# A change to a kernel

A Trainium2 kernel in Tile. Each change is traced through the code before it is run; then its result is given, and at the end why.

## The inputs

From the reference program:

~~~python
D_MODEL = 1024
BATCH = 1
SEQ = 4096
DEPTH = 1
DEC_BATCH = 1
DEC_SEQ = 1024
PAST_LEN = 128
N_MEM = 256
HEAD_DIM = 64
D_HY = 384
N_ATT_HEADS = 6
D_ATT = N_ATT_HEADS * HEAD_DIM
N_MEM_HEADS = 4
D_MEM = N_MEM_HEADS * HEAD_DIM
D_MIX = D_HY + D_ATT + D_MEM
D_IN = 3 * D_HY + 3 * D_ATT + D_MEM + D_MIX
FILTER_BANDS = 16
FILTER_EMB = 1 + 2 * FILTER_BANDS
FILTER_HIDDEN = 64
DECAY_TARGET = 1e-2
FAST_DECAY_PCT = 0.3
SLOW_DECAY_PCT = 1.5
DILATED_CONFIGS = ((128, 1), (512, 4), (2048, 16))
N_BUCKETS = 32
MAX_DISTANCE = 1024
RMS_EPS = 1e-6
NEG_INF = -1e30
kernel_name = 'hymba_hyena_dilated_memxattn_encoder'
_drawn_inputs = setup_inputs
def setup_inputs(seed: int = 0) -> dict:
    key = jax.random.key(seed)
    ks = jax.random.split(key, 24)
    f32 = jnp.float32
    nrm = lambda k, shape, s: jax.random.normal(k, shape, f32) * s
    gain = lambda k, shape: 1.0 + 0.02 * jax.random.normal(k, shape, f32)
    return {
        'x_prompt': jax.random.normal(ks[0], (BATCH, SEQ, D_MODEL), f32),
        'x_sample': jax.random.normal(ks[1], (DEC_BATCH, DEC_SEQ, D_MODEL), f32),
        'mem_prompt': jax.random.normal(ks[2], (BATCH, N_MEM, D_MODEL), f32),
        'mem_sample': jax.random.normal(ks[3], (DEC_BATCH, N_MEM, D_MODEL), f32),
        'norm_in': gain(ks[4], (DEPTH, D_MODEL)),
        'w_in': nrm(ks[5], (DEPTH, D_MODEL, D_IN), D_MODEL ** -0.5),
        'hy_conv_w': nrm(ks[6], (DEPTH, 3, 3 * D_HY), 3 ** -0.5),
        'hy_conv_b': nrm(ks[7], (DEPTH, 3 * D_HY), 0.02),
        'hy_filt_w1': nrm(ks[8], (DEPTH, FILTER_EMB, FILTER_HIDDEN), FILTER_EMB ** -0.5),
        'hy_filt_b1': nrm(ks[9], (DEPTH, FILTER_HIDDEN), 0.02),
        'hy_filt_freq': gain(ks[10], (DEPTH, FILTER_HIDDEN)),
        'hy_filt_w2': nrm(ks[11], (DEPTH, FILTER_HIDDEN, FILTER_HIDDEN), FILTER_HIDDEN ** -0.5),
        'hy_filt_b2': nrm(ks[12], (DEPTH, FILTER_HIDDEN), 0.02),
        'hy_filt_w3': nrm(ks[13], (DEPTH, FILTER_HIDDEN, 2 * D_HY), FILTER_HIDDEN ** -0.5),
        'hy_skip': nrm(ks[14], (DEPTH, D_HY), 1.0),
        'att_q_norm': gain(ks[15], (DEPTH, HEAD_DIM)),
        'att_k_norm': gain(ks[16], (DEPTH, HEAD_DIM)),
        'mem_norm': gain(ks[17], (DEPTH, D_MODEL)),
        'w_mem_kv': nrm(ks[18], (DEPTH, D_MODEL, 2 * D_MEM), D_MODEL ** -0.5),
        'mem_q_norm': gain(ks[19], (DEPTH, HEAD_DIM)),
        'mem_k_norm': gain(ks[20], (DEPTH, HEAD_DIM)),
        'w_out': nrm(ks[21], (DEPTH, D_MIX, D_MODEL), D_MIX ** -0.5),
        'rel_bias': nrm(ks[22], (N_BUCKETS, N_ATT_HEADS), 0.1),
    }
def setup_inputs(seed=0):
    import zlib
    import numpy as np
    out = dict(_drawn_inputs(seed))
    spreads = {}
    factors = {'norm_in': 3.165,
     'hy_conv_b': 3.739,
     'hy_filt_b1': 4.713,
     'hy_filt_freq': 6.913,
     'hy_filt_b2': 4.14,
     'att_q_norm': 49.01,
     'att_k_norm': 38.614,
     'mem_norm': 21.779,
     'mem_q_norm': 22.235,
     'mem_k_norm': 22.53,
     'rel_bias': 64.0}
    for name, (base, spread) in spreads.items():
        noise = np.random.default_rng([zlib.crc32(name.encode()), seed]).standard_normal(out[name].shape)
        drawn = base * np.exp(spread * noise) if base else spread * noise
        out[name] = __import__('jax').numpy.asarray(drawn.astype(out[name].dtype))
    for name, factor in factors.items():
        out[name] = (out[name] * factor).astype(out[name].dtype)
    return out
~~~

## The kernel

This version passes the check below. Parts that the changes do not touch are left out, as marked.

~~~python
import math
from contextlib import ExitStack
import numpy as np
import concourse.bass as bass
import concourse.tile as tile
from concourse import mybir
from concourse._compat import with_exitstack
from concourse.bass_isa import ReduceOp
from concourse.masks import make_identity
F32 = mybir.dt.float32
F32R = mybir.dt.float32r
F16 = mybir.dt.float16
I32 = mybir.dt.int32
AF = mybir.ActivationFunctionType
ALU = mybir.AluOpType
AX = mybir.AxisListType
PSUM = bass.MemoryType.PSUM
DRAM = bass.MemoryType.DRAM
P = 128
DM = 1024
KC = DM // P
DH = 384
H = 6
HM = 4
E = 64
NMEM = 256
EPS = 1e-6
NEG = -1e30
CONFIGS = ((128, 1), (512, 4), (2048, 16))
C_QH, C_QL, C_MQ, C_K = 0, 768, 1152, 1664
ROW = C_K + 768
E1 = E + 1
VH = H * E1
VW = VH + DH
YW = VH + H
N1 = 128
TWO_PI = 2.0 * math.pi
MAGIC = 12582912.0
def _split16(a):
    a = np.asarray(a, np.float64)
    hi = a.astype(np.float16)
    lo = (a - hi.astype(np.float64)).astype(np.float16)
    return hi, lo
def shape_constants(L):
    f32 = np.float32
    N = 2 * L
    NB = N // N1
# ... lines 48 to 59 left out
    def w_of(k1):
        ph = -TWO_PI * ((np.outer(n2, k2) / NB) % 1.0 + ((n2[:, None] * k1) % N) / N)
        return np.cos(ph), np.sin(ph)
    def real_of(k1):
        wr, wi = w_of(k1)
        return np.block([[wr, wi], [-wi, wr]]), np.block([[wr.T, -wi.T], [wi.T, wr.T]]) * 0.5
    q = P // (2 * NB)
    G = -(-K1 // q)
# ... lines 68 to 94 left out
def common_constants():
# ... lines 96 to 108 left out
    c["delta"] = np.ascontiguousarray(np.tile(np.abs(lin)[None, :], (P, 1)))
# ... lines 110 to 120 left out
    c["mask"] = np.tile(np.where(np.abs(rel) <= 64, 0.0, NEG).astype(np.float32)[None], (H, 1))
# ... lines 122 to 124 left out
IDLE_F, K_F, C_FFN = 50000, 2.6, 1800
K_C, IDLE_1, IDLE_2, IDLE_3, IDLE_M = 1.35, (34000, 28000), (9000, 16000), 18000, 60000
K_A, IDLE_A, GATE_IDLE = 0.77, 35000, 15000
LAG_I, WS_BUFS = 7, 6
MIX, K_Q = 0.3, 0.77
AHEAD = 2
GP = 6000000
PREP_AT = 0, 2, 4, 6
def weave(tc, *streams):
    live = [[g, 0.0, p] for g, p in streams]
    while live:
        s = min(live, key=lambda v: v[1])
        tc.cur_priority = s[2]
        try:
            s[1] += next(s[0])
        except StopIteration:
            live.remove(s)
        s[2] = tc.cur_priority
def scaled(gen, k):
    for cost in gen:
        yield cost * (k() if callable(k) else k)
def pipe(n, *stages):
    for t in range(n + max(lag for lag, _ in stages)):
        for lag, stage in stages:
            if 0 <= t - lag < n:
                yield from stage(t - lag)
class Layer:
    def __init__(self, ctx, tc, x, out, seqs):
        self.tc, self.nc = tc, tc.nc
        self.x, self.out, self.seqs = x, out, seqs
        self.const = ctx.enter_context(tc.tile_pool(name="const", bufs=1))
        self.dram = ctx.enter_context(tc.tile_pool(name="dram", bufs=1, space=DRAM))
        self.hts, self.rows, self.vrows = {}, {}, {}
        self.yc, self.ym, self.gt = {}, {}, {}
        self.s_d, self.x0_d, self.as_d, self.bs, self.cv = {}, {}, {}, {}, {}
        self.kmT, self.vm, self.rn = {}, {}, {}
    def ld(self, out, in_):
        self.nc.sync.dma_start(out=out, in_=in_)
    def st(self, out, in_):
        self.nc.sync.dma_start(out=out, in_=in_)
    def rsqrt(self, pool, v, n, tag):
        nc = self.nc
        y = pool.tile([P, n], F32, tag=tag + "y", name="rs_y")
        t = pool.tile([P, n], F32, tag=tag + "t", name="rs_t")
        nc.vector.reciprocal(t, v)
        nc.scalar.activation(out=y, in_=t, func=AF.Sqrt)
        nc.vector.tensor_tensor(out=t, in0=y, in1=y, op=ALU.mult)
        nc.vector.scalar_tensor_tensor(out=t, in0=t, scalar=-0.5, in1=v, op0=ALU.mult, op1=ALU.mult)
        nc.vector.scalar_tensor_tensor(out=y, in0=t, scalar=1.5, in1=y, op0=ALU.add, op1=ALU.mult)
        return y
    def pow2(self, out, m):
        self.nc.vector.tensor_single_scalar(
            out=out.bitcast(I32), in_=m.bitcast(I32), scalar=0x7F800000, op=ALU.bitwise_and
        )
    def wsplit(self, pool, parts, S, gain=None, tag="ws", bufs=3):
        nc = self.nc
        n = len(parts)
        ws = []
        a = pool.tile([P, 4, 4], F32, tag=tag + "a", name="wsa", bufs=2)
        for j, (src, _, _) in enumerate(parts):
            w = pool.tile([P, KC, P], F32, tag=tag, name="ws", bufs=bufs)
            self.ld(w, src)
            if gain is not None:
                nc.gpsimd.tensor_tensor(out=w, in0=w, in1=gain.unsqueeze(2).to_broadcast([P, KC, P]), op=ALU.mult)
            nc.vector.tensor_reduce(
                out=a[:, 0, j:j + 1], in_=w, axis=AX.XY, op=ALU.max, apply_absolute_value=True
            )
            ws.append(w)
        nc.gpsimd.partition_all_reduce(a[:, 1, :n], a[:, 0, :n], P, ReduceOp.max)
        nc.vector.tensor_scalar_max(a[:, 1, :n], a[:, 1, :n], 1e-30)
        self.pow2(a[:, 2, :n], a[:, 1, :n])
        nc.vector.tensor_scalar_mul(S, a[:, 2, :n], 1.0 / 16.0)
        nc.vector.reciprocal(a[:, 3, :n], S)
        for j, (_, dhi, dlo) in enumerate(parts):
            w = ws[j]
            nc.scalar.activation(out=dhi, in_=w, func=AF.Identity, scale=a[:, 3, j:j + 1])
            for k in range(0, KC, 4):
                nc.vector.scalar_tensor_tensor(
                    out=dlo[:, k:k + 4], in0=w[:, k:k + 4], scalar=a[:, 3, j:j + 1], in1=dhi[:, k:k + 4],
                    op0=ALU.mult, op1=ALU.subtract,
                )
    def wparts(self, src, cols, dst):
        return [
            (src[:, c:c + P].rearrange("(k p) n -> p k n", p=P), dst[:, :, 0, d * P:(d + 1) * P],
             dst[:, :, 1, d * P:(d + 1) * P])
            for d, c in cols
        ]
    def mm3(self, out, lh, ll, rh, rl, n, pick_l, pick_r, cols=512):
        nc = self.nc
        for k in range(n):
            nc.tensor.matmul(out, pick_l(lh, k), pick_r(rh, k), start=(k == 0), stop=False)
            nc.tensor.matmul(out, pick_l(lh, k), pick_r(rl, k), start=False, stop=False)
            nc.tensor.matmul(out, pick_l(ll, k), pick_r(rh, k), start=False, stop=(k == n - 1))
            yield 3 * 0.425 * cols
    def setup(self):
        nc, c, x = self.nc, self.const, self.x
        self.ident = c.tile([P, P], F32, name="ident")
        make_identity(nc, self.ident)
        self.ident16 = c.tile([P, P], F16, name="ident16")
        nc.vector.tensor_copy(self.ident16, self.ident)
        self.ones = c.tile([P, P], F32, name="ones")
        nc.vector.memset(self.ones, 1.0)
        self.g_in = c.tile([P, KC], F32, name="g_in")
        self.ld(self.g_in, x["norm_in"][0].rearrange("(k p) -> p k", p=P))
        self.cinv = {}
        for i, (off, L) in enumerate(self.seqs):
            self.kmT[i] = c.tile([P, 2 * HM, NMEM], F16, name=f"kmT{i}")
            self.vm[i] = c.tile([P, 2, HM * E1 + HM * E], F16, name=f"vm{i}")
            self.rows[i] = self.dram.tile([L, ROW], F16, name=f"rows{i}")
            self.vrows[i] = self.dram.tile([L, VW], F16, name=f"vrows{i}")
            self.s_d[i] = self.dram.tile([3, P, L], F32, name=f"s_d{i}")
            self.x0_d[i] = self.dram.tile([3, P, L], F32, name=f"x0_d{i}")
            self.cv[i] = self.dram.tile([3, P, L], F32, name=f"cv{i}")
            NB = 2 * L // N1
            G = -(-65 // (P // (2 * NB)))
            self.as_d[i] = self.dram.tile([P, NB, 768], F16, name=f"as_d{i}")
            self.as_d[i, "k"] = self.dram.tile([P, NB, 768], F16, name=f"as_k{i}")
            self.bs[i] = self.dram.tile([P, G, 768], F16, name=f"bs{i}")
            self.yc[i] = [self.dram.tile([L, YW], F32, name=f"yc{i}_{j}") for j in range(3)]
            self.ym[i] = self.dram.tile([L, 256], F32, name=f"ym{i}")
            self.gt[i] = [self.dram.tile([P, KC, 512], F32, name=f"gt{i}_{b}") for b in range(L // 512)]
            for b in range(L // 512):
                self.hts[i, b] = self.dram.tile([P, 4, 16, P], F16, name=f"hts{i}_{b}")
    def setup_late(self):
        nc, c, x = self.nc, self.const, self.x
        self.g_mem = c.tile([P, KC], F32, name="g_mem")
        self.ld(self.g_mem, x["mem_norm"][0].rearrange("(k p) -> p k", p=P))
        self.S_v = c.tile([P, H], F32, name="S_v")
        self.S_mem = c.tile([P, 4], F32, name="S_mem")
        gains = c.tile([P, 4, E], F32, name="gains")
        for i, nm in enumerate(("att_q_norm", "att_k_norm", "mem_q_norm", "mem_k_norm")):
            self.ld(gains[:, i], x[nm][0].partition_broadcast(P))
        self.gk = c.tile([P, 2, E], F32, name="gk")
        nc.vector.tensor_tensor(out=self.gk, in0=gains[:, 0:4:2], in1=gains[:, 1:4:2], op=ALU.mult)
        a = c.tile([P, 2, 4], F32, name="gsc")
        for i in range(2):
            nc.vector.tensor_reduce(
                out=a[:, i, 0:1], in_=self.gk[:, i], axis=AX.X, op=ALU.max, apply_absolute_value=True
            )
        nc.vector.tensor_scalar_max(a[:, :, 0:1], a[:, :, 0:1], 1e-30)
        self.pow2(a[:, :, 1:2], a[:, :, 0:1])
        nc.vector.reciprocal(a[:, :, 2:3], a[:, :, 1:2])
        for i in range(2):
            nc.vector.tensor_scalar_mul(self.gk[:, i], self.gk[:, i], a[:, i, 2:3])
        self.lsc = c.tile([P, 2, 3], F32, name="lsc")
        nc.vector.tensor_scalar_mul(self.lsc[:, :, 0:1], a[:, :, 1:2], E ** -0.5)
        nc.vector.tensor_scalar_mul(self.lsc[:, :, 1:2], a[:, :, 2:3], E ** 0.5)
        nc.vector.tensor_scalar_mul(self.lsc[:, :, 2:3], a[:, :, 1:2], -(E ** -0.5))
        self.dft = c.tile([P, 4, P], F16, name="dft")
        self.ld(self.dft, x["dft"].rearrange("p (a b) -> p a b", a=4))
        for i in range(len(self.seqs)):
            self.cinv[i] = c.tile([P, 2, 64], F16, name=f"cinv{i}")
            self.ld(self.cinv[i], x[f"cinv{i}"].rearrange("p (a b) -> p a b", a=2))
    def norm_rows(self, pool, srcs, batch):
        nc = self.nc
        xts = []
        for src in srcs:
            xts.append(pool.tile([P, DM], F32, tag="xt", name="xt", bufs=4))
            self.ld(xts[-1], src)
        for t0 in range(0, len(srcs), batch):
            v = pool.tile([P, batch], F32, tag=f"nv{batch}", name="nv", bufs=2)
            xns = []
            for t in range(batch):
                xn = pool.tile([P, DM], F32, tag="xn", name="xn", bufs=4)
                nc.scalar.activation(out=xn, in_=xts[t0 + t], func=AF.Square, accum_out=v[:, t:t + 1])
                xns.append(xn.bitcast(F16))
            nc.vector.tensor_scalar(out=v, in0=v, scalar1=1.0 / DM, scalar2=EPS, op0=ALU.mult, op1=ALU.add)
            r = self.rsqrt(pool, v, batch, f"n{batch}")
            for t, xn in enumerate(xns):
                xt = xts[t0 + t]
                nc.scalar.activation(out=xn[:, :DM], in_=xt, func=AF.Identity, scale=r[:, t:t + 1])
                nc.vector.scalar_tensor_tensor(
                    out=xn[:, DM:], in0=xt, scalar=r[:, t:t + 1], in1=xn[:, :DM], op0=ALU.mult, op1=ALU.subtract
                )
                yield xn
    def prep_block(self, pool, i, b, hT, batch):
        srcs = [self.x[f"x{i}"][t * P:(t + 1) * P, :] for t in range(4 * b, 4 * b + 4)]
        for t, xn in enumerate(self.norm_rows(pool, srcs, batch)):
            self.nc.sync.dma_start_transpose(out=hT[:, t], in_=xn)
            if t == 3:
                self.st(self.hts[i, b], hT)
            yield
    def qkv_weights(self, pool, wpool):
        nc = self.nc
        self.hA = [pool.tile([P, 16, P], F16, tag=f"r{j}", name=f"hA{j}", bufs=1) for j in range(3)]
        self.wA = [
            pool.tile([P, KC, 2, w], F16, tag=f"w{j}", name=f"wA{j}", bufs=1) for j, w in enumerate((512, 512, 384))
        ]
        self.mem23 = pool
        win = self.x["w_in"][0]
        src_cols = (
            [1152 + P * j for j in range(3)] + [2304 + P * j for j in range(2)]
            + [1536 + P * j for j in range(3)] + [1920 + P * j for j in range(3)]
        )
        S = self.const.tile([P, 11], F32, name="S_w")
        self.S2 = self.const.tile([P, 16], F32, name="S2")
        self.Sr = Sr = self.const.tile([P, 16], F32, name="Sr")
        for js, wA in zip(((0, 1, 2, 3), (4, 5, 6, 7), (8, 9, 10)), self.wA):
            parts = self.wparts(win, [(d, src_cols[j]) for d, j in enumerate(js)], wA)
            self.wsplit(wpool, parts, S[:, js[0]:js[-1] + 1], self.g_in, bufs=4)
            for j in js:
                dst = Sr[:, 2 * j:2 * j + 2] if j < 8 else self.S_v[:, 2 * j - 16:2 * j - 14]
                nc.vector.tensor_copy(dst, S[:, j:j + 1].to_broadcast([P, 2]))
        nc.vector.scalar_tensor_tensor(out=self.S2, in0=Sr, scalar=1.0 / E, in1=Sr, op0=ALU.mult, op1=ALU.mult)
    def qkv(self, pool, ps, extra):
        nc = self.nc
        S2, Sr = self.S2, self.Sr
        tiles = [(i, b) for i, (off, L) in enumerate(self.seqs) for b in range(L // P)]
        starts = (0, 512, 1024)
        zss, hs = {}, {}
        def load(n):
            i, b = tiles[n]
            hs[n] = self.hA[n % 3]
            self.ld(hs[n], self.hts[i, b // 4][:, b % 4])
        def products(n, gi):
            c0, wA = starts[gi], self.wA[gi]
            w, h = wA.shape[3], hs[n]
            if gi == 0:
                if n + 1 < len(tiles):
                    load(n + 1)
                zss[n] = pool.tile([P, 1024], F32, tag="zs", name="zs", bufs=2)
            z = ps.tile([P, 512], F32, tag="d", name="z", bufs=2)
            yield from self.mm3(
                z[:, :w], 0, 1, 0, 1, KC, lambda a, k: h[:, KC * a + k, :], lambda a, k: wA[:, k, a, :], w
            )
            if c0 < 1024:
                nc.scalar.activation(out=zss[n][:, c0:c0 + w], in_=z[:, :w], func=AF.Copy)
            else:
                self.v_rows(pool, tiles[n], z)
            if gi == 1:
                self.qk_rows(pool, tiles[n], zss.pop(n))
        load(0)
        end = len(tiles) - 2
        for n in range(end):
            if n >= len(tiles) // 2:
                self.tc.cur_priority += 100000
                next(extra, None)
                self.tc.cur_priority -= 100000
            for gi in range(3):
                yield from products(n, gi)
            self.row_done(tiles[n])
        for gi in range(3):
            for n in range(end, len(tiles)):
                yield from products(n, gi)
            self.gate_fetch(gi)
        for t in tiles[end:]:
            self.row_done(t)
    def row_done(self, t):
        if (t[1] + 1) * P == self.seqs[t[0]][1]:
            self.done.add(t[0])
    def v_rows(self, pool, t, zv):
        nc = self.nc
        i, b = t
        vr = pool.tile([P, VW], F16, tag="vr", name="vr", bufs=2)
        vh = vr[:, :VH].rearrange("p (h e) -> p h e", e=E + 1)
        vz = zv[:, :DH].rearrange("p (h e) -> p h e", e=E)
        nc.gpsimd.memset(vh[:, :, E:E + 1], 1.0)
        nc.scalar.activation(out=vh[:, :, 0:E], in_=vz, func=AF.Copy)
        nc.vector.tensor_tensor(
            out=vr[:, VH:].rearrange("p (h e) -> p h e", e=E), in0=vz, in1=vh[:, :, 0:E], op=ALU.subtract
        )
        self.st(self.vrows[i][b * P:(b + 1) * P, :], vr)
    def qk_rows(self, pool, t, zs):
        nc = self.nc
        i, b = t
        S2, Sr = self.S2, self.Sr
        sq = pool.tile([P, 1024], F32, tag="sq", name="sq", bufs=1)
        nc.gpsimd.tensor_tensor(out=sq, in0=zs, in1=zs, op=ALU.mult)
        v = pool.tile([P, 16], F32, tag="hv", name="hv", bufs=2)
        nc.vector.reduce_sum(out=v, in_=sq.rearrange("p (h e) -> p h e", e=E), axis=AX.X)
        nc.vector.tensor_tensor(out=v, in0=v, in1=S2, op=ALU.mult)
        nc.vector.tensor_scalar_add(v, v, EPS)
        r = self.rsqrt(pool, v, 16, "h")
        nc.vector.tensor_tensor(out=r, in0=r, in1=Sr, op=ALU.mult)
        qn = zs.rearrange("p (h e) -> p h e", e=E)
        nc.vector.tensor_tensor(out=qn, in0=qn, in1=r.unsqueeze(2).to_broadcast([P, 16, E]), op=ALU.mult)
        nc.gpsimd.tensor_tensor(
            out=qn[:, 10:16], in0=qn[:, 10:16],
            in1=self.gk[:, 0].unsqueeze(1).to_broadcast([P, 6, E]), op=ALU.mult,
        )
        rw = pool.tile([P, ROW], F16, tag="rw", name="rw", bufs=2)
        rqh = rw[:, C_QH:C_QL].rearrange("p (h a e) -> p h a e", a=2, e=E)
        rql = rw[:, C_QL:C_MQ].rearrange("p (h e) -> p h e", e=E)
        rm = rw[:, C_MQ:C_K].rearrange("p (h a e) -> p h a e", a=2, e=E)
        rk = rw[:, C_K:ROW].rearrange("p (h b e) -> p h b e", b=4, e=E)
        kn = qn[:, 10:16].rearrange("p (h b) e -> p h b e", b=2)
        for a in range(2):
            nc.scalar.activation(out=rqh[:, :, a, :], in_=qn[:, 0:6], func=AF.Copy)
        nc.vector.tensor_tensor(out=rql, in0=qn[:, 0:6], in1=rqh[:, :, 0, :], op=ALU.subtract)
        nc.scalar.activation(out=rm[:, :, 0, :], in_=qn[:, 6:10], func=AF.Copy)
        nc.vector.tensor_tensor(out=rm[:, :, 1, :], in0=qn[:, 6:10], in1=rm[:, :, 0, :], op=ALU.subtract)
        nc.scalar.activation(out=rk[:, :, 0:4:3, :], in_=kn, func=AF.Copy)
        nc.gpsimd.tensor_tensor(out=rk[:, :, 1:3, :], in0=kn, in1=rk[:, :, 0:4:3, :], op=ALU.subtract)
        self.st(self.rows[i][b * P:(b + 1) * P, :], rw)
    def memory_kv(self, pool, ps):
        nc, x = self.nc, self.x
        wm = pool.tile([P, KC, 2, 512], F16, name="wm", bufs=1)
        S = self.S_mem
        for j in (0, 2):
            self.wsplit(
                pool, self.wparts(x["w_mem_kv"][0], [(j + d, (j + d) * P) for d in range(2)], wm), S[:, j:j + 2],
                self.g_mem,
            )
        Sr = pool.tile([P, 2, 4], F32, name="Srm", bufs=1)
        for j in range(2):
            nc.vector.tensor_copy(Sr[:, 0, 2 * j:2 * j + 2], S[:, j:j + 1].to_broadcast([P, 2]))
        nc.vector.scalar_tensor_tensor(out=Sr[:, 1], in0=Sr[:, 0], scalar=1.0 / E, in1=Sr[:, 0], op0=ALU.mult, op1=ALU.mult)
        self.S_vm = self.const.tile([P, HM], F32, name="S_vm")
        for j in range(2):
            nc.vector.tensor_copy(self.S_vm[:, 2 * j:2 * j + 2], S[:, 2 + j:3 + j].to_broadcast([P, 2]))
        todo = [(i, b) for i in range(len(self.seqs)) for b in range(2)]
        hTs = []
        for xn in self.norm_rows(pool, [x[f"mem{i}"][b * P:(b + 1) * P, :] for i, b in todo], 4):
            hT = pool.tile([P, 16, P], F16, tag="hT", name="hT", bufs=4)
            nc.sync.dma_start_transpose(out=hT, in_=xn)
            hTs.append(hT)
        yield IDLE_M
        for n, (i, b) in enumerate(todo):
            hT = hTs[n]
            z = ps.tile([P, 512], F32, tag="e", name="z", bufs=2)
            yield from self.mm3(z, 0, 1, 0, 1, KC, lambda a, k: hT[:, KC * a + k, :], lambda a, k: wm[:, k, a, :])
            sq = pool.tile([P, 256], F32, tag="sq", name="sq", bufs=1)
            nc.scalar.activation(out=sq[:, 0:256], in_=z[:, :256], func=AF.Square)
            v = pool.tile([P, 4], F32, tag="mv", name="mv", bufs=2)
            nc.vector.reduce_sum(out=v, in_=sq[:, 0:256].rearrange("p (h e) -> p h e", e=E), axis=AX.X)
            nc.vector.tensor_tensor(out=v, in0=v, in1=Sr[:, 1], op=ALU.mult)
            nc.vector.tensor_scalar_add(v, v, EPS)
            r = self.rsqrt(pool, v, 4, "m")
            nc.vector.tensor_tensor(out=r, in0=r, in1=Sr[:, 0], op=ALU.mult)
            kn = pool.tile([P, 4, E], F32, tag="kn", name="kn", bufs=1)
            nc.vector.tensor_tensor(
                out=kn, in0=z[:, :256].rearrange("p (h e) -> p h e", e=E),
                in1=r.unsqueeze(2).to_broadcast([P, 4, E]), op=ALU.mult,
            )
            nc.vector.tensor_tensor(
                out=kn, in0=kn, in1=self.gk[:, 1].unsqueeze(1).to_broadcast([P, 4, E]), op=ALU.mult
            )
            rw = pool.tile([P, 2, HM, 2, E], F16, tag="mrw", name="mrw", bufs=1)
            for a in range(2):
                nc.scalar.activation(out=rw[:, 0, :, a, :], in_=kn, func=AF.Copy)
            for a in range(2):
                nc.vector.tensor_tensor(out=rw[:, 1, :, a, :], in0=kn, in1=rw[:, 0, :, a, :], op=ALU.subtract)
            nc.sync.dma_start_transpose(
                out=self.kmT[i][:, :, b * P:(b + 1) * P], in_=rw.rearrange("p a h b e -> p (a h b e)")
            )
            vh = self.vm[i][:, b, :HM * E1].rearrange("p (h e) -> p h e", e=E1)
            vz = z[:, 256:512].rearrange("p (h e) -> p h e", e=E)
            nc.gpsimd.memset(vh[:, :, E:E1], 1.0)
            nc.scalar.activation(out=vh[:, :, 0:E], in_=vz, func=AF.Copy)
            nc.vector.tensor_tensor(
                out=self.vm[i][:, b, HM * E1:].rearrange("p (h e) -> p h e", e=E), in0=vz, in1=vh[:, :, 0:E],
                op=ALU.subtract,
            )
            yield 0
    def bias_tables(self, pool, ps):
        nc, x, c = self.nc, self.x, self.const
        oh = pool.tile([32, 3, 3 * P], F32, name="oh", bufs=1)
        self.ld(oh, x["onehot"].rearrange("p (a b) -> p a b", a=3))
        rb = pool.tile([32, H], F32, name="rb", bufs=1)
        self.ld(rb, x["rel_bias"])
        mask = pool.tile([H, 3 * P], F32, name="mask", bufs=1)
        self.ld(mask, x["mask"])
        yield 6000
        self.tab_d = self.dram.tile([3, H, P * 384], F32, name="tab_d")
        for cf in range(3):
            e = ps.tile([P, 512], F32, tag="e", name="e", bufs=2)
            nc.tensor.matmul(e[:H, :384], rb, oh[:, cf, :], start=True, stop=True)
            t = pool.tile([H, 384], F32, tag="tb", name="tb", bufs=3)
            nc.vector.scalar_tensor_tensor(
                out=t, in0=e[:H, :384], scalar=self.lsc[:H, 0, 1:2], in1=mask, op0=ALU.mult, op1=ALU.add
            )
            self.st(self.tab_d[cf].rearrange("h (p x) -> h p x", x=384), t.unsqueeze(1).to_broadcast([H, P, 384]))
            yield 700
    def hyena_filter(self, pool, psf):
        nc, x = self.nc, self.x
        small = pool.tile([P, 5], F32, name="fsm", bufs=1)
        for j, nm in enumerate(("hy_filt_b1", "hy_filt_freq", "hy_filt_b2")):
            for a in range(2):
                self.ld(small[64 * a:64 * a + 64, j:j + 1], x[nm][0].unsqueeze(1))
        nc.vector.tensor_tensor(out=small[:, 3:4], in0=small[:, 0:1], in1=small[:, 1:2], op=ALU.mult)
        nc.vector.tensor_tensor(out=small[:, 4:5], in0=small[:, 2:3], in1=small[:, 1:2], op=ALU.mult)
        w1 = pool.tile([66, P], F32, name="fw1", bufs=1)
        w2 = pool.tile([P, P], F32, name="fw2", bufs=1)
        nc.vector.memset(w1, 0.0)
        nc.vector.memset(w2, 0.0)
        for a in range(2):
            self.ld(w1[33 * a:33 * a + 33, 64 * a:64 * a + 64], x["hy_filt_w1"][0])
            self.ld(w2[64 * a:64 * a + 64, 64 * a:64 * a + 64], x["hy_filt_w2"][0])
        w3 = pool.tile([P, DH], F32, tag="kt", name="fw3", bufs=2)
        for a in range(2):
            self.ld(w3[64 * a:64 * a + 64, :], x["hy_filt_w3"][0][:, a * DH:(a + 1) * DH])
        m = pool.tile([P, 6], F32, name="fm", bufs=1)
        nc.vector.tensor_reduce(out=m[:, 0:1], in_=w3, axis=AX.X, op=ALU.max, apply_absolute_value=True)
        nc.gpsimd.partition_all_reduce(m[:, 1:2], m[:, 0:1], P, ReduceOp.max)
        nc.vector.tensor_scalar_max(m[:, 1:2], m[:, 1:2], 1e-18)
        self.pow2(m[:, 2:3], m[:, 1:2])
        nc.vector.tensor_scalar_mul(m[:, 2:3], m[:, 2:3], 1.0 / 16.0)
        nc.vector.reciprocal(m[:, 3:4], m[:, 2:3])
        w3s = pool.tile([P, 2, DH], F16, name="fw3s", bufs=1)
# ... lines 524 to 529 left out
        delta = pool.tile([P, DH], F32, tag="kt", name="delta", bufs=2)
        self.ld(delta, x["delta"])
        yield from self.filter_time(pool, psf, small, w1, w2, w3s, delta, m)
    def filter_time(self, pool, psf, small, w1, w2, w3s, delta, m):
        nc, x = self.nc, self.x
        hid, dec, step, ksum = {}, {}, {}, {}
        for i, (off, L) in enumerate(self.seqs):
            hid[i] = pool.tile([P, L], F32, name=f"hid{i}", bufs=1)
            tneg = pool.tile([P, 2], F32, name=f"tneg{i}", bufs=1)
            self.ld(tneg, x[f"tneg{i}"])
            dec[i] = pool.tile([P, DH], F32, name=f"dec{i}", bufs=1)
            nc.scalar.activation(out=dec[i], in_=delta, func=AF.Exp, scale=tneg[:, 0:1])
            step[i] = pool.tile([P, DH], F32, name=f"step{i}", bufs=1)
            nc.scalar.activation(out=step[i], in_=delta, func=AF.Exp, scale=tneg[:, 1:2])
            ksum[i] = pool.tile([P, DH], F32, name=f"ksum{i}", bufs=1)
        bd = [pool.tile([P, 2, 8, P], F16, name=f"bd{j}", bufs=1) for j in range(2)]
        for j in range(2):
            nc.gpsimd.memset(bd[j], 0.0)
        def sin_layer(dst, src_ps, frb):
            a = pool.tile([P, 512], F32, tag="fa", name="fa", bufs=2)
            r = pool.tile([P, 512], F32, tag="fr", name="fr", bufs=2)
# ... lines 551 to 563 left out
        def first(n):
            i, b = blocks[n]
            ft = pool.tile([66, 512], F32, tag="ft", name="ft", bufs=2)
            self.ld(ft, x[f"feats{i}"][:, b * 512:(b + 1) * 512])
            p1 = psf.tile([P, 512], F32, tag="e", name="p1", bufs=2)
            nc.tensor.matmul(p1, w1, ft, start=True, stop=True)
            yield C_FFN
            h1s[n] = pool.tile([P, 512], F32, tag="h1", name="h1", bufs=3)
            sin_layer(h1s[n], p1, small[:, 3:4])
        def second(n):
            i, b = blocks[n]
            p2 = psf.tile([P, 512], F32, tag="f", name="p2", bufs=3)
            nc.tensor.matmul(p2, w2, h1s.pop(n), start=True, stop=True)
            yield C_FFN
            sin_layer(hid[i][:, b * 512:(b + 1) * 512], p2, small[:, 4:5])
# ... lines 579 to 600 left out
        def taps(n):
# ... lines 602 to 605 left out
            f = psf.tile([P, 512], F32, tag="e", name="f", bufs=2)
# ... lines 607 to 610 left out
            kt = pool.tile([P, DH], F32, tag="kt", name="kt", bufs=2)
            nc.vector.tensor_tensor(out=kt, in0=f[:, :DH], in1=dec[i], op=ALU.mult)
            nc.gpsimd.tensor_tensor(out=dec[i], in0=dec[i], in1=step[i], op=ALU.mult)
            ks = kss[n] = pool.tile([P, 2, DH], F16, tag="ks", name="ks", bufs=3)
# ... lines 615 to 621 left out
        def stage1(n):
            i, n2 = cols[n]
            if n2 % 4 == 0:
                avs[0] = pool.tile([P, 4, 2, DH], F16, tag="fav", name="fav", bufs=1)
            av, ks = avs[0], kss.pop(n)
            a1 = psf.tile([P, 512], F32, tag="f", name="a1", bufs=3)
# ... lines 628 to 637 left out
        for i in range(len(self.seqs)):
            kn = psf.tile([P, 512], F32, tag="e", name="kn", bufs=2)
            nc.tensor.matmul(kn[:, :DH], self.ones, ksum[i], start=True, stop=True)
            yield 650
            v = pool.tile([P, DH], F32, tag="kt", name="kv", bufs=2)
            nc.vector.tensor_scalar(out=v, in0=kn[:, :DH], scalar1=m[:, 4:5], scalar2=None, op0=ALU.add)
            self.rn[i] = self.const.tile([P, DH], F32, name=f"rn{i}")
            nc.vector.tensor_scalar_mul(self.rn[i], self.rsqrt(pool, v, DH, "kr"), 128.0 / 16.0)
    def groups_of(self, i):
        NB = 2 * self.seqs[i][1] // N1
        return NB, P // (2 * NB)
    def load_stage(self, pool, i, src, g0, n, tag, nb, bufs=2):
        nc = self.nc
        NB, q = self.groups_of(i)
        if q == 1:
            t = pool.tile([P, nb, 768], F16, tag=tag, name=tag, bufs=bufs)
# ... lines 654 to 657 left out
        t = pool.tile([P, nb, 768], F16, tag=tag, name=tag, bufs=bufs)
# ... lines 659 to 676 left out
    def batches(self, i, nb):
        NB, q = self.groups_of(i)
        if q > 1:
            return [(g, min(nb, 17 - g)) for g in range(0, 17, nb)]
        return [(0, 1)] + [(g, min(nb, 64 - g)) for g in range(1, 64, nb)] + [(64, 1)]
    def hyena_weights(self, pool, wpool):
        nc, x = self.nc, self.x
        wh = pool.tile([P, KC, 2, 1152], F16, name="wh", bufs=1)
        cw = pool.tile([P, 9, 3], F32, name="cw", bufs=1)
        cb = pool.tile([P, 9], F32, name="cb", bufs=1)
        self.hy = wh, cw, cb
        for js in ((0,), (3, 6), (1, 4, 7), (2, 5, 8)):
            sh = pool.tile([P, len(js)], F32, name=f"Sh{js[0]}", bufs=1)
            self.wsplit(wpool, self.wparts(x["w_in"][0], [(j, j * P) for j in js], wh), sh, self.g_in, bufs=WS_BUFS)
            if js[0] == 0:
                for j in range(3):
                    self.ld(cw[:, :, j], x["hy_conv_w"][0][j].rearrange("(c p) -> p c", p=P))
                self.ld(cb, x["hy_conv_b"][0].rearrange("(c p) -> p c", p=P))
            for n, j in enumerate(js):
                nc.vector.tensor_scalar_mul(cw[:, j], cw[:, j], sh[:, n:n + 1])
            yield
    def hyena_proj(self, pool, ps):
        nc = self.nc
        tail = pool.tile([P, 9, 2], F32, name="tail", bufs=1)
        self.smax = {}
        blocks = [(i, b) for i, (off, L) in enumerate(self.seqs) for b in range(L // 512)]
        def load(n, batch=1):
            hT = pool.tile([P, 4, 16, P], F16, tag="hB", name="hB", bufs=2)
            return hT, self.prep_block(pool, *blocks[n], hT, batch)
        self.tc.cur_priority -= 1500000
        with self.pool("p1w", side="right") as wpool:
            ws = self.hyena_weights(pool, wpool)
            nxt, prep = load(0, 4)
            for _ in prep:
# ... lines 711 to 716 left out
        for n, (i, b) in enumerate(blocks):
            L = self.seqs[i][1]
            nb = L // 512
            if b == 0:
                self.smax[i] = self.const.tile([P, 3, nb], F32, name=f"smax{i}")
# ... lines 722 to 728 left out
            for c in range(3):
                us = []
                for g in range(3):
# ... lines 732 to 734 left out
                    z = ps.tile([P, 512], F32, tag="d", name="zh", bufs=2)
# ... lines 736 to 740 left out
                    zb = pool.tile([P, 516], F32, tag="zb", name="zb", bufs=2)
# ... lines 742 to 750 left out
                    u = pool.tile([P, 514], F32, tag=f"u{g}", name="u", bufs=1)
# ... lines 752 to 768 left out
    def att_tiles(self):
        out = []
        for i, (off, L) in enumerate(self.seqs):
            for cf, (win, dil) in enumerate(CONFIGS):
                n = L // dil
                if n == 64:
# ... lines 775 to 786 left out
    def load_group(self, pool, g):
# ... lines 788 to 791 left out
        qT = g["qT"] = pool.tile([P, 9, 256], F16, tag="qT", name="qT", bufs=AHEAD + 1)
# ... lines 793 to 795 left out
        kT = pool.tile([P, 6, 384], F16, tag="kT", name="kT", bufs=AHEAD + 1)
        nk = g["k1"] - g["k0"]
        v = pool.tile([P, 3, VW], F16, tag="v", name="v", bufs=2)
# ... lines 799 to 804 left out
        else:
# ... lines 806 to 811 left out
            g["chunks"] = {s: j for j, s in enumerate(cuts)}
            full = [j for j, (s, e) in enumerate(zip(cuts, ends)) if e - s == 128]
            part = [j for j, (s, e) in enumerate(zip(cuts, ends)) if e - s != 128]
            if full:
                f0, nf = full[0], len(full)
# ... lines 817 to 824 left out
    def work_list(self):
        def spread(a, b, start=0.0):
            keyed = [(n / len(a), 0, n, g) for n, g in enumerate(a)]
            keyed += [(start + (1.0 - start) * (n + 0.5) / len(b), 1, n, g) for n, g in enumerate(b)]
            return [v[3] for v in sorted(keyed, key=lambda v: v[:3])]
        groups = self.att_tiles()
        out = []
        for i, (off, L) in enumerate(self.seqs):
            mine = [g for g in groups if g["seq"] == i]
            mine = spread(mine, [dict(seq=i, mem=True, q0=256 * b, nq=256) for b in range(L // 256)])
            out = spread(out, mine, MIX) if out else mine
        return out
    def attention(self, pool, ps):
        nc = self.nc
        zero = pool.tile([P, 256], F32, name="zero", bufs=1)
# ... lines 840 to 848 left out
        tiles = [(gi, t) for gi, g in enumerate(groups) for t in range(g["nq"] // P)]
        state = {}
        def scores(n):
# ... lines 852 to 880 left out
            pt = st["pt"] = pool.tile([P, H, 256], F32, tag="pt", name="pt", bufs=4)
            st["y"] = pool.tile([P, YW], F32, tag="y", name="y", bufs=4)
            mx = st["mx"] = pool.tile([P, H], F32, tag="mx", name="mx", bufs=4)
            qs = slice(t * P, (t + 1) * P)
            for heads in units:
                s = ps.tile([P, 2, 256], F32, tag="e", name="s", bufs=2)
# ... lines 887 to 907 left out
        def exps(n):
            st = state[n]
            nh, y, pt, W = st["H"], st["y"], st["pt"], st["W"]
            nc.vector.tensor_scalar_mul(y[:, VH:VH + nh], st["mx"][:, :nh], -1.0)
            for h in range(nh):
                nc.scalar.activation(out=pt[:, h, :W], in_=pt[:, h, :W], func=AF.Exp, bias=y[:, VH + h:VH + h + 1])
                yield 0
        def turns(n):
# ... lines 916 to 918 left out
            for pr in range(st["H"] // 2):
                tt = ps.tile([P, 2, 2, P], F32, tag="f", name="tt", bufs=3)
# ... lines 921 to 923 left out
                th = pool.tile([P, 2, 2, P], F16, tag="th", name="th", bufs=4)
                tl = pool.tile([P, 2, 2, P], F16, tag="tl", name="tl", bufs=4)
# ... lines 926 to 937 left out
        def values(n):
# ... lines 939 to 941 left out
            yp = ps.tile([P, 512], F32, tag="g", name="yp", bufs=1)
# ... lines 943 to 967 left out
    def attended(self, pool, st, yp):
        nc = self.nc
        g, q0, y = st["g"], st["q0"], st["y"]
        if st["mem"]:
            sm = pool.tile([P, HM], F32, tag="sm", name="sm", bufs=3)
# ... lines 973 to 988 left out
    def gate_prep(self, pool):
        self.wgd = self.dram.tile([P, 8, KC * 2 * P], F16, name="wgd")
        self.Sg = self.const.tile([P, 8], F32, name="Sg")
        for j in range(8):
            w = pool.tile([P, KC, 2, P], F16, tag="wgp", name="wgp", bufs=1)
            self.wsplit(pool, self.wparts(self.x["w_in"][0], [(0, 2560 + j * P)], w), self.Sg[:, j:j + 1], self.g_in, tag="gws", bufs=1)
            self.st(self.wgd[:, j, :], w.rearrange("p k a n -> p (k a n)"))
            yield
    def gate_fetch(self, step):
# ... lines 998 to 1000 left out
        def chunks(*where):
            for j, tag in where:
                w = self.wg[j] = pool.tile([P, KC, 2, P], F16, tag=tag, name="wg", bufs=1)
                self.ld(w, self.wgd[:, j, :].rearrange("p (k a n) -> p k a n", k=KC, a=2))
# ... lines 1005 to 1007 left out
        if step < 2:
            self.hG.append(pool.tile([P, 4, 16, P], F16, tag=f"w{step}", name="hG", bufs=1))
            self.gate_block(step)
        else:
            chunks((2, "r0"), (3, "r1"), (4, "r2"))
            w = pool.tile([P, 3, KC, 2, P], F16, tag="w2", name="wg", bufs=1)
# ... lines 1014 to 1017 left out
    def gate_block(self, n):
        i, b = [(i, b) for i, (off, L) in enumerate(self.seqs) for b in range(L // 512)][n]
        self.ld(self.hG[n % 2], self.hts[i, b])
        return self.hG[n % 2]
    def gates(self, pool, ps):
# ... lines 1023 to 1026 left out
        for n, (i, b) in enumerate(blocks):
# ... lines 1028 to 1030 left out
            for j in range(8):
                z = ps.tile([P, 512], F32, tag="d", name="zg", bufs=2)
# ... lines 1033 to 1037 left out
                o = pool.tile([P, 512], F32, tag="go", name="go", bufs=3)
                nc.scalar.activation(out=o, in_=z, func=AF.Identity, scale=Sg[:, j:j + 1])
                self.st(self.gt[i][b][:, j, :], o)
    def long_conv(self, ps, i):
        nc, x = self.nc, self.x
        L = self.seqs[i][1]
        NB, q = self.groups_of(i)
        nb = L // 512
        m = self.const.tile([P, 3, 4], F32, name=f"lm{i}")
# ... lines 1047 to 1052 left out
        with self.pool("pc1") as sub:
            s16 = sub.tile([P, 3, 2 * L], F16, name="s16", bufs=1)
            for t0 in range(0, L, 1024):
                for c in range(3):
                    sv = s16[:, c].rearrange("p (a l) -> p a l", a=2)
                    t = sub.tile([P, 1024], F32, tag="sl", name="sl", bufs=2)
# ... lines 1059 to 1071 left out
        with self.pool("pc3") as sub:
            big = sub.tile([P, 3, L], F32, name="big", bufs=1)
            yield from self.conv_stage3(sub, ps, i, big, m)
    def conv_stage1(self, pool, ps, i, s16):
        nc = self.nc
        L = self.seqs[i][1]
# ... lines 1078 to 1080 left out
        def turn(n2):
            tp = ps.tile([P, 1024], F16, tag="f", name="tp", bufs=3)
            for c in range(3):
                nc.tensor.transpose(tp[:, c * P:(c + 1) * P], views[c][:, n2, :], self.ident16)
            yield 180
            tss[n2] = pool.tile([P, DH], F16, tag="ts", name="ts", bufs=3)
            nc.scalar.activation(out=tss[n2], in_=tp[:, :DH], func=AF.Copy)
        def stage1(n2):
            if n2 % 4 == 0:
                avs[0] = pool.tile([P, 4, 2, DH], F16, tag="av", name="av", bufs=2)
            av, ts = avs[0], tss.pop(n2)
            a1 = ps.tile([P, 512], F32, tag="e", name="a1", bufs=2)
            nc.tensor.matmul(a1[:, :DH], self.dft[:, 2, :], ts, start=True, stop=False)
            nc.tensor.matmul(a1[:, :DH], self.dft[:, 3, :], ts, start=False, stop=True)
            yield 330
            nc.scalar.activation(out=av[:, n2 % 4, 0], in_=a1[:, :DH], func=AF.Copy)
            nc.vector.tensor_tensor(out=av[:, n2 % 4, 1], in0=a1[:, :DH], in1=av[:, n2 % 4, 0], op=ALU.subtract)
            if n2 % 4 == 3:
                self.st(self.as_d[i][:, n2 - 3:n2 + 1, :], av.rearrange("p n a c -> p n (a c)"))
        yield from pipe(NB, (2, stage1), (0, turn))
    def conv_stage2(self, pool, ps, i):
        nc, x = self.nc, self.x
        NB, q = self.groups_of(i)
        PASSES = ((0, 0), (0, 1), (1, 0))
# ... lines 1105 to 1109 left out
        def load(nb):
            g0, n = batches[nb]
            w = loaded[nb] = {}
            w["k"] = self.load_stage(pool, i, self.as_d[i, "k"], g0, n, "fk2", 4)
            w["x"] = self.load_stage(pool, i, self.as_d[i], g0, n, "fa2", 4)
            w["m"] = pool.tile([P, 4, 2, 2, P], F16, tag="mt", name="mt", bufs=3)
            self.ld(w["m"][:, :n], x[f"mats{i}"][g0:g0 + n].rearrange("g p (m a b) -> p g m a b", m=2, a=2))
        load(0)
        def spectrum(g):
# ... lines 1119 to 1123 left out
            kt = kts[g] = pool.tile([P, 2, DH], F32, tag="kt", name="kt", bufs=3)
            kp = ps.tile([P, 512], F32, tag="e", name="kp", bufs=2)
# ... lines 1126 to 1137 left out
        def product(g):
# ... lines 1139 to 1141 left out
            xp = ps.tile([P, 512], F32, tag="f", name="xp", bufs=3)
# ... lines 1143 to 1148 left out
            t = [pool.tile([P, DH], F32, tag=f"p{v}", name="p", bufs=2) for v in range(2)]
# ... lines 1150 to 1157 left out
            yy = yys[g] = pool.tile([P, 2, DH], F16, tag="yy", name="yy", bufs=LAG_I)
            nc.scalar.activation(out=yy[:, 0], in_=t[0], func=AF.Copy)
            nc.gpsimd.tensor_tensor(out=yy[:, 1], in0=t[0], in1=yy[:, 0], op=ALU.subtract)
        def inverse(g):
# ... lines 1162 to 1164 left out
            if j == 0:
                w["o"] = pool.tile([P, 4, 2, DH], F16, tag="bo", name="bo", bufs=2)
            bo = w["o"]
            bp = ps.tile([P, 512], F32, tag="e", name="bp", bufs=2)
# ... lines 1169 to 1176 left out
    def conv_stage3(self, pool, ps, i, out, m):
        nc = self.nc
        L = self.seqs[i][1]
# ... lines 1180 to 1182 left out
        def load(n0):
            bt = pool.tile([P, nbat, 768], F16, tag="bt", name="bt", bufs=2)
# ... lines 1185 to 1198 left out
        for n0 in range(0, NB, nbat):
# ... lines 1200 to 1202 left out
            for c in range(3):
                o = ps.tile([P, nbat, 64], F32, tag="f", name="o", bufs=3)
# ... lines 1205 to 1216 left out
    def out_weights(self, pool, wpool):
        nc, x = self.nc, self.x
        self.wo = wo = pool.tile([P, KC, 2, DM], F32R, name="wo", bufs=1)
        for k in range(KC):
            w = wpool.tile([P, DM], F32, tag="wos", name="wos", bufs=2)
            self.ld(w, x["w_out"][0][k * P:(k + 1) * P, :])
            nc.scalar.activation(out=wo[:, k, 0], in_=w, func=AF.Copy)
            nc.vector.tensor_tensor(out=wo[:, k, 1], in0=w, in1=wo[:, k, 0].bitcast(F32), op=ALU.subtract)
    def output(self, lpool, rpool, ps):
        nc, x, wo = self.nc, self.x, self.wo
        skip = lpool.tile([P, 3], F32, name="skip", bufs=1)
        self.ld(skip, x["hy_skip"][0].rearrange("(c p) -> p c", p=P))
        B = 256
        blocks = [(i, b) for i, (off, L) in enumerate(self.seqs) for b in range(L // B)]
        def hy(n):
# ... lines 1232 to 1235 left out
            for nm, d in (("hc", self.cv[i]), ("hs", self.s_d[i]), ("hx", self.x0_d[i])):
                t = pool.tile([P, 3, B], F32, tag=nm, name=nm, bufs=1)
                self.ld(t, d[:, :, sl].rearrange("c p l -> p c l"))
                ld3.append(t)
            g = pool.tile([P, KC, B], F32, tag="gg", name="gg", bufs=1)
# ... lines 1241 to 1249 left out
            mx = pool.tile([P, 3, B], F32, tag="mxh", name="mxh", bufs=1)
            nc.gpsimd.tensor_tensor(out=mx, in0=cvt, in1=g[:, 0:3], op=ALU.mult)
            return g, mx
        def merge(n, t):
# ... lines 1254 to 1256 left out
            y3 = pool.tile([P, 3, YW], F32, tag="y3", name="y3", bufs=2)
            for j in range(3):
                self.ld(y3[:, j], self.yc[i][j][t0:t0 + P])
            ya = pool.tile([P, 640], F32, tag="ya", name="ya", bufs=2)
            self.ld(ya[:, DH:640], self.ym[i][t0:t0 + P])
            xr = pool.tile([P, DM], F32, tag="xr", name="xr", bufs=2)
            self.ld(xr, x[f"x{i}"][t0:t0 + P, :])
            w = pool.tile([P, 3, H], F32, tag="mw", name="mw", bufs=2)
            d = pool.tile([P, 3, H], F32, tag="md", name="md", bufs=2)
# ... lines 1266 to 1297 left out
        def mixed(k):
# ... lines 1299 to 1302 left out
            hi = rpool.tile([P, KC, P], F32R, tag="mhi", name="mhi", bufs=2)
            lo = rpool.tile([P, KC, P], F32R, tag="mlo", name="mlo", bufs=2)
            mm = rpool.tile([P, 5, P], F32, tag="mm", name="mm", bufs=2)
            for c0, nchunk in ((0, 4), (4, 1)):
                tp = ps.tile([P, 4, P], F32, tag="f", name="ot", bufs=3)
# ... lines 1308 to 1318 left out
        for k, (n, t) in enumerate(todo):
# ... lines 1320 to 1325 left out
            for hf in range(2):
# ... lines 1327 to 1330 left out
                o = ps.tile([P, 512], F32, tag="d", name="oo", bufs=2)
# ... lines 1332 to 1340 left out
    def load_tables(self, pool):
        nc = self.nc
        self.tab = []
        for cf in range(3):
            t = pool.tile([P, H, 256], F32, name=f"tab{cf}", bufs=1)
# ... lines 1346 to 1351 left out
        bm = pool.tile([P, P], F32, name="bm", bufs=1)
        self.ld(bm, self.x["bmask"])
        self.tabp = pool.tile([P, H, P], F32, name="tabp", bufs=1)
# ... lines 1355 to 1357 left out
    def pool(self, name, space=None, side=None):
        kw = {"space": space} if space is not None else {}
        return self.tc.tile_pool(name=name, bufs=1, side=side, reuse_waits="tile", **kw)
    def run(self):
        with self.tc.manual_schedule(engines={mybir.EngineType.PE}):
            self.phases()
    def phases(self):
# ... lines 1365 to 1368 left out
        def sub(gen, side=None):
            with self.pool("sub", side=side) as pool:
                yield from gen(pool)
        with self.pool("ps", PSUM) as ps:
            with self.pool("p1") as pool:
                def filters():
                    yield IDLE_F
                    self.setup_late()
                    yield from scaled(sub(lambda p: self.hyena_filter(p, ps), "right"), K_F)
                    yield from scaled(sub(lambda p: self.bias_tables(p, ps), "right"), K_F)
# ... lines 1379 to 1381 left out
            def dense():
                with self.pool("p2a", side="right") as wpool:
                    with self.pool("p2w", side="right") as tpool:
                        self.qkv_weights(wpool, tpool)
                    tc.cur_priority = 5 * step
                    with self.pool("p2", side="right") as pool:
                        yield from self.qkv(pool, ps, self.gate_prep(wpool))
                    tc.cur_priority = 8 * step
                    self.gating = True
                    with self.pool("p3g", side="right") as pool:
                        yield from self.gates(pool, ps)
            def side():
                for i in range(last + 1):
                    yield from scaled(self.long_conv(ps, i), K_C)
                yield from sub(lambda p: self.memory_kv(p, ps))
                tc.cur_priority = 6 * step
                with self.pool("p3") as pool:
                    yield from scaled(self.attention(pool, ps), lambda: K_A if self.gating else K_Q)
            weave(tc, (dense(), 3 * step), (side(), 4 * step))
            tc.cur_priority = 9 * step
            with self.pool("p4w") as wpool:
                with self.pool("p4s") as tpool:
                    self.out_weights(wpool, tpool)
                with self.pool("p4l") as lpool, self.pool("p4r", side="right") as rpool:
                    for _ in self.output(lpool, rpool, ps):
                        pass
@with_exitstack
def tile_layer(ctx: ExitStack, tc: tile.TileContext, x, out, seqs):
    Layer(ctx, tc, x, out, seqs).run()
_SEQS = ((0, 4096), (4096, 1024))
_PARAMS = [
# ... lines 1413 to 1416 left out
def device_inputs(inputs, seqs, xs, mems):
    arrays = {n: np.ascontiguousarray(inputs[n]) for n in _PARAMS}
    arrays.update(common_constants())
    for i, (off, L) in enumerate(seqs):
        arrays[f"x{i}"] = np.ascontiguousarray(np.asarray(inputs[xs[i]]).reshape(L, DM))
        arrays[f"mem{i}"] = np.ascontiguousarray(np.asarray(inputs[mems[i]]).reshape(NMEM, DM))
        for k, v in shape_constants(L).items():
            arrays[f"{k}{i}"] = v
    return {k: np.ascontiguousarray(v) for k, v in arrays.items()}
def kernel(**inputs):
# ... lines 1427 to 1432 left out
    for name, a in arrays.items():
        feed[f"in_{name}"] = a
        aps[name] = nc.dram_tensor(f"in_{name}", a.shape, mybir.dt.from_np(a.dtype), kind="ExternalInput").ap()
    outs = [nc.dram_tensor(f"out_{i}", (L, DM), F32, kind="ExternalOutput").ap() for i, (_, L) in enumerate(seqs)]
# ... lines 1437 to 1443 left out
~~~

## The check

Each version is built for the chip and then run in the instruction-level simulator with its race detector on. The run must end, and the outputs must be finite and agree with the reference within bounds. A version can fail by a data race, a semaphore race, a deadlock, NaN or inf, wrong values, a read of memory that it has not written, or a refusal by the build. The simulator fills memory that was never written with NaN and refuses most reads of bytes that still belong to an earlier tile. Tile gives a tile its slot at its first write; tiles of one tag take their slots in the order in which the code first writes them, while other ready work may be reordered; a deadlock over slots is found when the kernel is built.

## Change 1, to the kernel above

~~~diff
--- before.py
+++ after.py
@@ -319,9 +319,9 @@
         S = self.const.tile([P, 11], F32, name="S_w")
         self.S2 = self.const.tile([P, 16], F32, name="S2")
         self.Sr = Sr = self.const.tile([P, 16], F32, name="Sr")
-        for js, wA in zip(((0, 1, 2, 3), (4, 5, 6, 7), (8, 9, 10)), self.wA):
-            parts = self.wparts(win, [(d, src_cols[j]) for d, j in enumerate(js)], wA)
-            self.wsplit(wpool, parts, S[:, js[0]:js[-1] + 1], self.g_in, bufs=4)
+        for js in ((0, 1), (2, 3), (4, 5), (6, 7), (8, 9, 10)):
+            parts = self.wparts(win, [(j % 4, src_cols[j]) for j in js], self.wA[js[0] // 4])
+            self.wsplit(wpool, parts, S[:, js[0]:js[-1] + 1], self.g_in, bufs=3)
             for j in js:
                 dst = Sr[:, 2 * j:2 * j + 2] if j < 8 else self.S_v[:, 2 * j - 16:2 * j - 14]
                 nc.vector.tensor_copy(dst, S[:, j:j + 1].to_broadcast([P, 2]))
~~~

### Trace

1. The diff has one hunk, in `qkv_weights`.
 - The loop header: three groups of (4, 4, 3) column blocks become five, `((0, 1), (2, 3), (4, 5), (6, 7), (8, 9, 10))`.
 - The `parts` line: the destination block index becomes `j % 4` and the tile becomes `self.wA[js[0] // 4]`.
 - The `wsplit` call: tag `ws` in pool `p2w` goes from 4 slots to 3. Tag `wsa` (2 slots) is now taken five times.
 - PSUM and hand-written semaphores are untouched.

2. Does each block land where it did? `wparts` writes `dst[:, :, 0, d * P:(d + 1) * P]` and the same columns of plane 1.
 - First trip: j = 0, 1, tile 0 // 4 = 0, d = 0, 1, columns 0:256 of wA[0].
 - Second: j = 2, 3, tile 2 // 4 = 0, d = 2, 3, columns 256:512.
 - Third: tile 4 // 4 = 1, d = 0, 1. Fourth: tile 6 // 4 = 1, d = 2, 3.
 - Last: tile 8 // 4 = 2, d = 0, 1, 2, columns 0:384 of the tile whose width is 384.

 The old `enumerate(js)` gave d = 0..3, 0..3, 0..2 for the same j. All 11 blocks in both planes are written, so `products` finds no unwritten column in `wA[:, k, a, :]`. The source columns `src_cols[j]` are indexed by the same j.

3. Are the scales the same numbers? `S[:, js[0]:js[-1] + 1]` is 0:2, 2:4, 4:6, 6:8, 8:11, with widths 2, 2, 2, 2, 3, equal to n in each call. In `wsplit` each part has its own column: `out=a[:, 0, j:j + 1]`, then the all-reduce over partitions for `a[:, 1, :n]`, then the power of two. No maximum crosses columns, so regrouping leaves each block's power of two unchanged. The inner j of `wsplit` is its own enumeration from 0, so `a[:, 3, j:j + 1]` pairs with `ws[j]`. Values agree exactly.

4. Can three slots of `ws` lock up? `wsplit` loads all n tiles of a group before any is released, because the last reader is the `dlo` subtraction in the second loop. The need is n ≤ bufs, and the largest n is 3.
 - Group (0, 1): two slots.
 - Group (2, 3): block 2 takes the third slot; block 3 waits for block 0 or 1, whose readers need only group one's data.
 - Group (4, 5): again waits only on older tiles.
 - Group (8, 9, 10): needs all three, and every holder belongs to a finished or finishing earlier group.

 No older reader depends on a newer tile, so no cycle forms.

5. Does `wsa` with two slots form one instead? The third group's `a` is first written by its `tensor_reduce`, after the first group's `a` is released by its `dhi` and `dlo` reads of `a[:, 3, ...]`. Those wait on nothing of group three. The chain stays forward for five uses. Only columns :n of `a` are read, and the reduction loop fills exactly those before the all-reduce, so no unwritten column is read.

6. Are the copies after each call still fed? For j in (0, 1), `Sr[:, 0:2]` and `Sr[:, 2:4]` read S columns 0 and 1, just written by `tensor_scalar_mul(S, ...)`. For j = 8, 9, 10 the targets are `S_v` 0:2, 2:4, 4:6. All 16 columns of `Sr` are filled before `self.S2` is formed after the loop, and that trace order gives Tile the dependency.

7. Is anything illegal or too large? The widths 2 and 3 replace 4 and 3 on the same instructions and engines, and `memory_kv` calls `wsplit` with n = 2 as well. One `ws` slot is 8 * 128 * 4 = 4096 bytes per partition, so the pool shrinks by 4 KiB. `p2w` closes before `p2` opens, so the layout of the larger pools does not grow.

8. Does reusing a `w` slot sooner race? The new load by `self.ld(w, src)` overwrites a tile read by GpSimd, Vector and Scalar. The tile's release depends on all its accessors, ending with the `dlo` reads, so the DMA is ordered after them. The Trainium skill says a DMA is complete only at its full semaphore count; Tile emits that wait for the multiply that follows. The matmuls do not feed this code, so PE's fixed order adds no back edge.

9. The riskiest new access is the last group's load into all three slots, closed by n = 3 = bufs and by the earlier groups' release through `dlo`. No fault was found; left-out lines of `phases` and `gate_fetch` do not touch this loop's slots. The forecast is a pass with the same values and some lost overlap.

Verdict before the run: it passes the check (chance of passing: 96 in 100).

### Result

The version passed the check.

## Why change 1 passed

A near version deadlocked:

~~~text
DeadlockException: Deadlock detected!
Tile ws_5910 (needed by I-5911, InstDMACopy from kernel.py::162) is waiting for a slot of tag 'ws' (without tag= or offset=, a tile's tag is its name) of pool 'p2w' (bufs=3); all of that tag's slots are held by ws_5898, ws_5902, ws_5906.
Tile wg_16214 (needed by I-16215, InstDMACopy from kernel.py::162) is waiting for a slot of tag 'r0' of pool 'p2a' (bufs=1); all of that tag's slots are held by hA0_5888.
Tile wg_16216 (needed by I-16217, InstDMACopy from kernel.py::162) is waiting for a slot of tag 'r1' of pool 'p2a' (bufs=1); all of that tag's slots are held by hA1_5889.
[cut]
~~~

From that version to this one:

~~~diff
--- before.py
+++ after.py
@@ -320,6 +320,6 @@
         self.S2 = self.const.tile([P, 16], F32, name="S2")
         self.Sr = Sr = self.const.tile([P, 16], F32, name="Sr")
-        for js, wA in zip(((0, 1, 2, 3), (4, 5, 6, 7), (8, 9, 10)), self.wA):
-            parts = self.wparts(win, [(d, src_cols[j]) for d, j in enumerate(js)], wA)
+        for js in ((0, 1), (2, 3), (4, 5), (6, 7), (8, 9, 10)):
+            parts = self.wparts(win, [(j % 4, src_cols[j]) for j in js], self.wA[js[0] // 4])
             self.wsplit(wpool, parts, S[:, js[0]:js[-1] + 1], self.g_in, bufs=3)
             for j in js:
~~~

`wsplit` loads every part of a group in its first loop and reads each tile for the last time in its second loop, in the `dlo` subtraction. That subtraction needs `a[:, 3, j:j + 1]`, computed after all n tiles have been reduced. A group therefore needs n slots of tag `ws` at once. This rule comes from the code.

The near version kept the groups `(0, 1, 2, 3), (4, 5, 6, 7), (8, 9, 10)` with `bufs=3`. Its message shows `ws_5910` waiting while `ws_5898`, `ws_5902` and `ws_5906` hold all three slots: likely the fourth tile of the first group. The three holders cannot be released until the fourth has been reduced. The waits for `r0` and `r1`, held by `hA0_5888` and `hA1_5889`, are likely later victims.

The new loop header makes the largest group three, equal to the slots. Groups of two that overlap wait only for older groups, whose readers need nothing newer. The `parts` line keeps the values: `j % 4` and `self.wA[js[0] // 4]` send all 11 blocks to the old columns. Each part has its own scale column, so regrouping changes no scale.

On a chip. No chip run of this version is shown, and a pass in the simulator leaves that open.

The trace in hindsight. The forecast was right. Step 4 decided it: it counted n against bufs and named the `dlo` subtraction as the last reader, the same count that the near version fails. Steps 2 and 3 closed the risk of wrong values, with 4 + 4 + 3 = 11 blocks and scale widths 2, 2, 2, 2, 3. The pass settles that the build finds no slot cycle with three `ws` slots and two `wsa` slots, and that the outputs stay within bounds. The "lost overlap" of step 9 is not settled, since no timing is shown.

To carry over. When a tag's slot count is cut or its loop regrouped, compare the slots with the largest number of tiles written before the first of them can have its last read; when regrouping, also check that each part keeps its destination and scale column.
